# A change to a kernel

A Trainium2 kernel in raw Bass. Each change is traced through the code before it is run; then its result is given, and at the end why.

## The inputs

From the reference program:

~~~python
D_MODEL = 2048
BATCH = 1
SEQ = 256
DEPTH = 1
D_MIX = D_MODEL
D_RWKV = D_MIX // 2
RWKV_HEAD = 64
RWKV_HEADS = D_RWKV // RWKV_HEAD
D_POOL = D_MIX - D_RWKV
POOL_WINDOWS = (2, 4, 8, 16)
N_POOL_GROUPS = len(POOL_WINDOWS)
POOL_GROUP = D_POOL // N_POOL_GROUPS
DECAY_LORA = max(32, int(round(1.8 * D_RWKV ** 0.5 / 32)) * 32)
AAA_LORA = max(32, int(round(1.8 * D_RWKV ** 0.5 / 32)) * 32)
GATE_LORA = max(32, int(round(0.6 * D_RWKV ** 0.8 / 32)) * 32)
RWKV_SPLITS = (D_RWKV, 2 * D_RWKV, 3 * D_RWKV, 3 * D_RWKV + DECAY_LORA, 3 * D_RWKV + DECAY_LORA + AAA_LORA)
N_RWKV_COLS = 3 * D_RWKV + DECAY_LORA + AAA_LORA + GATE_LORA
D_IN = N_RWKV_COLS + D_POOL
D_FF = ((8 * D_MODEL // 3 + 255) // 256) * 256
CONV_WIDTH = 3
N_MOD = 6
RMS_EPS = 1e-6
GN_EPS = 64e-5
L2_EPS = 1e-12
D_CONV = D_MODEL // 2
N_HEADS = 16
N_KV_HEADS = 4
HEAD_DIM = 64
D_ATTN = N_HEADS * HEAD_DIM
D_KV = N_KV_HEADS * HEAD_DIM
WINDOW = 128
BLOCK = 128
ROPE_THETA = 10000.0
EPS = 1e-6
def setup_inputs(seed=0):
    out = dict(first_inputs(seed))
    for name, value in second_inputs(seed + 1).items():
        if name != "x":
            out[name + "_2"] = value
    return out
def setup_inputs(seed=0):
    import zlib
    import numpy as np
    out = dict(_drawn_inputs(seed))
    spreads = {}
    factors = {'a0': 3.887,
     'ln_x_w': 3.633,
     'ln_x_b': 8.0,
     'pool_b': 8.0,
     'conv_b': 7.147,
     'norm_mix_g_2': 2.962,
     'b_gate_2': 8.0,
     'sink_logits_2': 64.0,
     'norm_ffn_g_2': 14.03,
     'ffn_conv_b_2': 13.757,
     'norm_final_g_2': 7.875}
    for name, (base, spread) in spreads.items():
        noise = np.random.default_rng([zlib.crc32(name.encode()), seed]).standard_normal(out[name].shape)
        drawn = base * np.exp(spread * noise) if base else spread * noise
        out[name] = jnp.asarray(drawn.astype(out[name].dtype))
    for name, factor in factors.items():
        out[name] = (out[name] * factor).astype(out[name].dtype)
    return out
~~~

## The kernel

This version passes the check below. Parts that the changes do not touch are left out, as marked.

~~~python
from contextlib import ExitStack
import concourse.bass as bass
from concourse import mybir
ALU = mybir.AluOpType
ACT = mybir.ActivationFunctionType
AX = mybir.AxisListType
F32 = mybir.dt.float32
F32R = mybir.dt.float32r
P = 128
T = 256
DM = 2048
KT = DM // P
HEAD = 64
# ... lines 14 to 20 left out
CH = 64
CHUNK = 2048
HALF = CHUNK // 2
RING = 4
DKT = 15
NGROUP = 4
NQ = 16
NKV = 4
RMS_EPS = 1e-6
GN_EPS = 64e-5
L2_EPS = 1e-12
# ... lines 32 to 35 left out
SEGMENTS = 5
# ... lines 37 to 93 left out
N_CRES = 386
# ... lines 95 to 111 left out
    return HALF_STEPS.index(n) if n in HALF_STEPS else None
# ... lines 113 to 122 left out
FOUR_ORDER = {"wout": (0, 1, 2, 3, 8, 9, 10, 11, 12, 13, 14, 15, 4, 5, 6, 7), "up1": range(KT), "qkv": range(KT), "up2": range(KT)}
def blocks_program(nc, stream, x_in, param_in, lora_in, pool_w_in, pool_inv_in, res_in, wkv_in, att_in, out):
    with ExitStack() as ctx:
        def sb(name, shape, dt=F32):
            return ctx.enter_context(nc.sbuf_tensor(name, shape, dt))
        def sem(name):
            return ctx.enter_context(nc.semaphore(name))
# ... lines 130 to 135 left out
        par = sb("par", [P, N_PARAM])
        res = sb("res", [P, N_CRES])
        mod = sb("mod", [P, 6, KT])
        gs = sb("gs", [P, 2, KT])
        om_mu = sb("om_mu", [P, 27])
        om_ka = sb("om_ka", [P, NR])
        pbs = sb("pbs", [P, NR])
# ... lines 143 to 149 stand in the diff
        joined = sb("joined", [P, 2, T])
        small = sb("small", [P, 32])
        base = -(-nc.sbuf_base // 32) * 32
        end = nc.sbuf_usable_end
# ... lines 154 to 181 left out
        zmat = rec("zmat", [P, 8, CH])
# ... lines 183 to 193 left out
        t2 = rec("t2", [P, 2, T])
        dc = rec("dc", [P, 2, 4])
        cw = rec("cw", [P, N_CWKV])
        kk, bv, t1 = yb[:, 0:2], yb[:, 2:4], ft[:, :]
# ... lines 198 to 205 left out
        qkv = att("qkv", [P, 12, T])
# ... lines 207 to 213 left out
        prob = att("prob", [P, 2, 2, T])
        catt = att("catt", [P, N_CATT])
# ... lines 216 to 221 stand in the diff
        rms_eps = res[:, 384:385]
        gn_eps = res[:, 385:386]
        prodmask = cw[:, 0:256]
        eye = cw[:, 640:704]
        scanmask = cw[:, 704:960]
        cos, sin = catt[:, 0:256], catt[:, 256:512]
# ... lines 228 to 233 stand in the diff
        lora_loaded, wkv_loaded = sem("lora_loaded"), sem("wkv_loaded")
        pool_loaded, att_loaded = sem("pool_loaded"), sem("att_loaded")
        out_stored = sem("out_stored")
        hi_ready, lo_ready, half_used, tile_sum = sem("hi_ready"), sem("lo_ready"), sem("half_used"), sem("tile_sum")
        token_shifted, tapped, opened, gate_ready = sem("token_shifted"), sem("tapped"), sem("opened"), sem("gate_ready")
        ada_used, ada_copied, ada_turned, mod_ready = sem("ada_used"), sem("ada_copied"), sem("ada_turned"), sem("mod_ready")
        crep_ready, derived = sem("crep_ready"), sem("derived")
        sq_ready, ssq_ready, stat_ready, std_ready = sem("sq_ready"), sem("ssq_ready"), sem("stat_ready"), sem("std_ready")
        normed, ahi_ready, a_ready = sem("normed"), sem("ahi_ready"), sem("a_ready")
        xnew = sem("xnew")
        scaled, gated, silu_ready = sem("scaled"), sem("gated"), sem("silu_ready")
# ... lines 245 to 250 stand in the diff
        bonus_in, bonus_sum, bonus_added, prep_done = sem("bonus_in"), sem("bonus_sum"), sem("bonus_added"), sem("prep_done")
        products, products_masked, turned, tok_ready = sem("products"), sem("products_masked"), sem("turned"), sem("tok_ready")
        level_ready, level_z, level_zs, level_t, level_done = (
            sem("level_ready"), sem("level_z"), sem("level_zs"), sem("level_t"), sem("level_done"))
        wide_zero, widened, r_mm, r_ready, u_mm, u_ready = sem("wide_zero"), sem("widened"), sem("r_mm"), sem("r_ready"), sem("u_mm"), sem("u_ready")
        s_mm, s_ready, y_mm, y_ready = sem("s_mm"), sem("s_ready"), sem("y_mm"), sem("y_ready")
        mean_sum, centred, var_in, var_sum, gn_std, gn_out, mixed = (
            sem("mean_sum"), sem("centred"), sem("var_in"), sem("var_sum"), sem("gn_std"), sem("gn_out"), sem("mixed"))
        pool_z, pool_mm, pool_out = sem("pool_z"), sem("pool_mm"), sem("pool_out")
        rot_mm, roped, vt_mm, vt_ready = sem("rot_mm"), sem("roped"), sem("vt_mm"), sem("vt_ready")
        score_mm, masked, shifted, expd, divided = sem("score_mm"), sem("masked"), sem("shifted"), sem("expd"), sem("divided")
        av_mm, av_ready = sem("av_mm"), sem("av_ready")
        kk_half, kk_raw, normed_y, convolved = sem("kk_half"), sem("kk_raw"), sem("normed_y"), sem("convolved")
        yahi_ready, ya_ready, merged = sem("yahi_ready"), sem("ya_ready"), sem("merged")
        pt_mm, pt_ready, o_mm, oahi_ready, oa_ready = sem("pt_mm"), sem("pt_ready"), sem("o_mm"), sem("oahi_ready"), sem("oa_ready")
# ... lines 266 to 280 left out
        def pcol(name, n, count=1):
            return par[:, bass.ds(PCOL[name] + n, count)] if not isinstance(n, int) else par[:, PCOL[name] + n:PCOL[name] + n + count]
        def one(t, n):
            if isinstance(n, int):
                return t[:, n]
            return t[:, bass.ds(n, 1)].rearrange("p o n -> p (o n)")
        def col(t, n):
            return t[:, n:n + 1] if isinstance(n, int) else t[:, bass.ds(n, 1)]
        def flat(t):
            return t.rearrange("p a b -> p (a b)")
# ... lines 291 to 293 left out
        SUMS = ["x0", "x1", "x2", "x4", "x5"]
# ... lines 295 to 298 left out
            def link(ins):
                now["n"] += 1
                ins.then_inc(counter, 1)
                eng.wait_ge(counter, now["n"] + now["per"] * now["i"])
# ... lines 303 to 371 left out
        def _(pe):
# ... lines 373 to 376 left out
            def blocks_product(k, t, blocks, pair, starts, stops, ready=None):
                for n, (b, kt) in enumerate(blocks):
# ... lines 379 to 381 left out
                    last = n == len(blocks) - 1
# ... lines 383 to 409 left out
            def ada_chunk(r, n):
                kt = n % KT
# ... lines 412 to 414 left out
                src = raw[:, r % RING].rearrange("p k n -> p (k n)")
                for g in range(4):
                    mm = nc.tensor.matmul(ada[32 * g:32 * g + 32, :], crep[:, kt], src[:, 512 * g:512 * g + 512],
                                          start=kt == 0, stop=kt == KT - 1, tile_position=(0, 32 * g))
                mm.then_inc(ada_used, 1)
            def ada_turn(n):
                pe.wait_ge(ada_copied, n + 1)
                for b in range(4):
                    mm = nc.tensor.transpose(aux[:, b * P:(b + 1) * P], ada_row[:, b * P:(b + 1) * P], ident)
                mm.then_inc(ada_turned, 1)
# ... lines 425 to 440 stand in the diff
                for kt in range(KT):
                    ada_chunk(KT * v + kt, KT * v + kt)
                if v == 0:
                    ada_turn(0)
                else:
                    pe.wait_ge(mod_ready, 1)
# ... lines 447 to 452 stand in the diff
                if j >= 2:
                    pe.wait_ge(lora_out, 4 * (j - 2) + 4)
                for w, rows in enumerate((slice(0, LORA), slice(LORA, P))):
                    for p in range(2):
                        d = (2 * j + p) * P
                        mm = nc.tensor.matmul(work[2 * (j % 2) + w][:, p * T:(p + 1) * T], lora_w[rows, 0, d:d + P],
                                              lora_x[rows, 0], start=True, stop=True)
                mm.then_inc(lora_mm, 1)
            def lora_gate(j):
                pe.wait_ge(lora_out, 12 if j < 2 else 16)
                for p in range(2):
                    d = (2 * j + p) * P
                    dst = work[j % 4][:, p * T:(p + 1) * T]
# ... lines 466 to 469 left out
            def hold(signal, value):
                pe.wait_ge(signal, value)
                pe.sem_inc(pe_held, 1)
            def products_step(g):
                hold(prep_done, g + 1)
                for m in range(8):
                    q, p, hh = m // 4, m // 2 % 2, m % 2
                    rows = slice(64 * q, 64 * q + 64)
                    for e in range(2):
                        c = 2 * hh + e
                        for w in range(2):
                            dst = work[m // 2][64 * e:64 * e + 64, (m % 2) * 256 + w * 128:(m % 2) * 256 + w * 128 + 128]
                            mm = nc.tensor.matmul(dst, bk[rows, p, w, c * CH:(c + 1) * CH],
                                                  ar[rows, p, c].rearrange("p a t -> p (a t)"), start=True, stop=True,
                                                  tile_position=(64 * q, 64 * e))
                    if m % 2 == 1:
                        mm.then_inc(products, 1)
            def turn_step(g):
                pe.wait_ge(products_masked, 4 * g + 4)
                hold(token_shifted, LORA_CHUNKS + 6 + 6 * g)
                for n in range(12):
                    ph, w = n // 3, n % 3
                    p, hh = ph // 2, ph % 2
                    cols = slice(hh * P, hh * P + P)
                    src = vraw[:, p, cols] if w == 2 else bk[:, p, w, cols]
# ... lines 495 to 529 left out
            def av_step(g):
                hold(level_done, 6 * g + 1)
                for c in range(4):
                    e, heads = rows_of(c)
                    for m, p, q, ph in heads:
                        at = ((c // 2) * 4 + 2 * p + q) * CH
                        mm = nc.tensor.matmul(work[3][e:e + 64, at:at + CH], nb[e:e + 64, m, 2],
                                              tok[e:e + 64, ph, 2, 64 * q:64 * q + 64], start=True, stop=True,
                                              tile_position=(e, e))
                mm.then_inc(av_mm, 1)
            def r_step(g, c):
                hold(s_ready, 3 * g + c)
                e, heads = rows_of(c)
                for m, p, q, ph in heads:
                    rows = slice(64 * q, 64 * q + 64)
# ... lines 545 to 547 left out
            def u_step(g, c):
# ... lines 549 to 554 left out
                for m, p, q, ph in heads:
                    at = (2 * p + q) * CH
                    src = av[e:e + 64, 0, 2 * p + q] if c == 0 else rs[e:e + 64, 2 * p + q]
# ... lines 558 to 560 left out
            def s_step(g, c):
                hold(u_ready, 4 * g + c + 1)
                e, heads = rows_of(c)
                for keys, values, pair in ((1, None, 0), (0, us, 0), (1, None, 1), (0, us, 1)):
                    for m, p, q, ph in heads[2 * pair:2 * pair + 2]:
                        cols = slice(64 * q, 64 * q + 64)
# ... lines 567 to 570 left out
            def y_step(g, c):
# ... lines 572 to 577 left out
                for p in range(2):
# ... lines 579 to 581 left out
                    for values in (None, us):
                        for m, _, q, ph in heads[2 * p:2 * p + 2]:
                            rows = slice(64 * q, 64 * q + 64)
                            dst = work[3][rows, p * T + c * CH:p * T + (c + 1) * CH]
                            lhs = tok[e:e + 64, ph, 2, rows] if values is None else values[e:e + 64, 2 * p + q]
                            mm = nc.tensor.matmul(dst, lhs, nb[e:e + 64, m, 3 if values is None else 1],
                                                  start=values is None and c == 0, stop=values is not None,
                                                  tile_position=(e, 64 * q))
                mm.then_inc(y_mm, 1)
            def head_sum(src):
                return nc.tensor.matmul(aux[:, :], headones, flat(src[:, :]), start=True, stop=True)
            def mean_step(g):
                pe.wait_ge(y_ready, g + 1)
# ... lines 595 to 618 stand in the diff
                        12: (mean_step, ())}
                states = {(7, 1): 0, (9, 0): 1, (10, 1): 2}
                for part, steps in ((0, first), (1, then)):
# ... lines 622 to 632 left out
            def quarter(s, q):
# ... lines 634 to 640 left out
                blocks = [(b, 8 * (h % 2) + b) for b in range(4 * (q % 2), 4 * (q % 2) + 4)]
# ... lines 642 to 644 left out
            def opening():
                for n in range(16):
# ... lines 647 to 652 left out
                    if 5 <= n <= 8:
                        lora_gate(n - 5)
                    ada_chunk(ADA_PLACE[n], ADA0 + n)
                    if n == 6:
                        kk_step(0)
                    if n == 14:
                        bonus_step(0)
            def pool_step(j):
                pe.wait_ge(pool_z, j + 1)
                if j == 0:
# ... lines 663 to 670 left out
            def segment(s):
                last = s == SEGMENTS - 1
                for n in range(16):
                    steps = recurrence_step(n, s - 1)
                    for part in range(2):
                        for q in quarters(s, n, part):
                            quarter(s, q)
                        if part == 1 and n % 2 == 0 and not last:
                            for a in (n, n + 1):
                                ada_chunk(ADA_PLACE[KT * s + a], ADA0 + KT * s + a)
                        next(steps)
                    if n == 2:
                        pe.wait_ge(bonus_added, s)
                        ada_turn(s + 1)
                    if n == 7 and not last:
                        kk_step(s)
                    if n == 14 and not last:
                        bonus_step(s)
                    if 13 <= n and last:
# ... lines 690 to 711 left out
                with pe.Fori(0, 4) as i:
                    body(i)
# ... lines 714 to 725 stand in the diff
            loop("cvb", 12, 2, None)
            pe.wait_ge(att_loaded, 16)
            pe.wait_ge(tile_sum, FIRST_TILE["cvb"])
            for p in range(2):
                mm = nc.tensor.matmul(work[0][:, p * T:(p + 1) * T], rot, qkv[:, 8 + p], start=True, stop=True)
# ... lines 731 to 736 left out
            def attend(n, i, kv):
                j = 4 * kv + i
                if n == 0:
                    pe.wait_ge(roped, j + 2)
                    nc.tensor.matmul(work[0][:, 0:T], rot, one(qkv, 4 * kv + i), start=True, stop=True).then_inc(rot_mm, 1)
# ... lines 742 to 780 left out
            with pe.Fori(0, 4) as i:
                for n in range(8):
                    k = 2 * FIRST_CHUNK["ao"] + n
                    t = FIRST_TILE["ao"] + n
                    tile_wait(t, i, 8)
                    pair = ya2 if n % 2 == 0 else oa2
# ... lines 787 to 798 stand in the diff
            def cut_hi(k, i=0, dh=0, dr=0):
                if isinstance(i, int) and k + dh * i >= 2 * N_WEIGHT_CHUNKS:
# ... lines 801 to 808 left out
                cut_hi(2 * FIRST_CHUNK[phase] + n + 3, i, 2 * body, body if dr is None else dr)
            def done(phase, n, i, body):
# ... lines 811 to 817 stand in the diff
                    act.wait_ge(half_used, READ_BEFORE[fill])
                def four(i):
                    for q in range(4):
                        act.wait_ge(normed, 16 * (f if f == 0 else f - 1 if f < 4 else f - 2) + q + 1 + 4 * i)
                        if shift is None:
                            nc.scalar.activation(one(ahi, 4 * i + q), yb[:, q], ACT.Copy).then_inc(ahi_ready, 1)
# ... lines 824 to 834 left out
            def square(name, ct, i, step, source):
# ... lines 836 to 838 left out
                nc.scalar.activation(ft[:, ct % 2], source, ACT.Square).then_inc(sq_ready, 1)
# ... lines 840 to 870 left out
            def lora_decay(j):
                act.wait_ge(lora_mm, j + 1)
                for w, (dst, bias) in enumerate(((mix, "w0"), (aa, "a0"))):
                    for p in range(2):
                        nc.scalar.activation(dst[:, 2 * j + p], work[2 * (j % 2) + w][:, p * T:(p + 1) * T], ACT.Sigmoid,
                                             bias=pcol(bias, 2 * j + p)).then_inc(lora_out, 1)
            def shifted_tile(s, m):
# ... lines 878 to 881 left out
                dst = (kraw, rraw, vraw)[m // 2][:, m % 2]
# ... lines 883 to 897 left out
            def widen(g, c):
# ... lines 899 to 905 left out
                for q in range(2):
                    rows = slice(64 * q, 64 * q + 64)
                    ins = nc.scalar.activation(wide[rows, :, rows], state[rows, c % 2], ACT.Copy)
                ins.then_inc(widened, 1)
            def variance_in(g):
                act.wait_ge(centred, g + 1)
# ... lines 912 to 918 stand in the diff
                    nc.scalar.activation(t2[:, p], t2[:, p], ACT.Identity, scale=pcol("ln_w", p + 2 * g), bias=pcol("ln_b", p + 2 * g))\
                        .then_inc(normed_y, 1)
            def decay_out(i):
                act.wait_ge(cumulated, i + 1)
                nc.scalar.activation(flat(ep[:]), flat(en[:]), ACT.Exp, scale=-EXP_HALF).then_inc(decays, 1)
                nc.scalar.activation(flat(ea[:]), flat(ea[:]), ACT.Exp, scale=-EXP_HALF).then_inc(decays, 1)
                act.wait_ge(decays, 2 + 3 * i)
                nc.scalar.activation(flat(en[:]), flat(en[:]), ACT.Exp, scale=EXP_HALF).then_inc(decays, 1)
            def square_keys(i):
                act.wait_ge(kk_raw, i + 1)
# ... lines 929 to 935 stand in the diff
                    return
# ... lines 937 to 939 left out
            def pool_outputs(j):
                act.wait_ge(pool_mm, j + 1)
                for d in range(2):
                    nc.scalar.activation(mix[:, NR + 2 * j + d], work[j % 3][:, d * T:(d + 1) * T], ACT.Identity,
                                         scale=pcol("pool_scale", 2 * j + d), bias=pbs[:, 2 * j + d:2 * j + d + 1])\
# ... lines 945 to 947 left out
            def segment(s):
                g, last = s - 1, s == SEGMENTS - 1
# ... lines 950 to 1084 left out
            residual("wout", "x1", True)
            std("x1")
            fill_hi("h2", 3, "up1")
            up("up1", "conv_w", "conv_b", 2, 0)
# ... lines 1089 to 1095 stand in the diff
                lead("qkv", n, 0, 0)
            with act.Fori(0, 2) as i:
                for n in range(24):
                    lead("cvb", n, i, 12)
                    if n % 6 == 5:
                        act.wait_ge(opened, n // 6 + 1 + 4 * i)
                        nc.scalar.activation(one(yahi, n // 6 + 4 * i), ft[:, (n // 6) % 2], ACT.Copy).then_inc(yahi_ready, 1)
            act.wait_ge(vt_mm, 1)
            nc.scalar.activation(flat(vtok[:]), work[1][:, :], ACT.Copy).then_inc(vt_ready, 1)
            def attend(n, i, kv):
                j = 4 * kv + i
                if n == 2:
                    act.wait_ge(shifted, 2 * j + 1)
                    for e in range(2):
                        for b in range(2):
                            nc.scalar.activation(prob[:, e, b], prob[:, e, b], ACT.Exp, bias=small[:, 4 + 2 * e + b:5 + 2 * e + b],
                                                 accum_out=small[:, 12 + 2 * e + b:13 + 2 * e + b]).then_inc(expd, 1)
                    act.wait_ge(shifted, 2 * j + 2)
                    nc.scalar.activation(small[:, 8:12], small[:, 8:12], ACT.Exp).then_inc(expd, 1)
# ... lines 1115 to 1124 left out
            for kv in range(2):
                def body(i, kv=kv):
                    for n in range(8):
                        cut_hi(2 * FIRST_CHUNK["gates"] + 32 * kv + n + 3, i, 8, 4)
                        if n % 2 == 1:
                            j = 16 * kv + n // 2
                            act.wait_ge(tile_sum, FIRST_TILE["gates"] + j + 1 + 4 * i)
                            nc.scalar.activation(one(gates, j + 4 * i), one(gates, j + 4 * i), ACT.Sigmoid,
                                                 bias=pcol("b_gate", j + 4 * i)).then_inc(gate_ready, 1)
# ... lines 1134 to 1151 left out
            for q in range(1, 4, 2):
                act.wait_ge(xnew, KT + q + 1)
                act.dma_start(out[:, 4 * q:4 * q + 4], x[:, 4 * q:4 * q + 4]).then_inc(out_stored, 16)
        @block.vector
        def _(dve):
# ... lines 1157 to 1168 left out
            def join(dst, phase, j, i=0, per=0, four=False):
# ... lines 1170 to 1172 left out
                    dve.wait_ge(half_used, 2 * FIRST_CHUNK[phase] + (j + 1) * HALVES[phase] + HALVES[phase] * per * i)
                halves = tile_bank((phase, j) if four else FIRST_TILE[phase] + j).rearrange("p (h t) -> p t h", h=2)
# ... lines 1175 to 1188 stand in the diff
                    dve.wait_ge(ahi_ready, 16 * f + q + 1 + 4 * i)
                    nc.vector.scalar_tensor_tensor(out=one(alo, q + 4 * i), in0=yb[:, q],
                                                   scalar=0.0 if shift is None else col(mod[:, shift], q + 4 * i),
                                                   in1=one(ahi, q + 4 * i).bitcast(F32), op0=ALU.add, op1=ALU.subtract)\
                        .then_inc(a_ready, 1)
                def four(i):
                    normed_tile(0, i)
                    normed_tile(1, i)
                    for q in range(4):
                        if q < 2:
                            normed_tile(q + 2, i)
                        low_tile(q, i)
                four(0)
                if phase is None:
                    with dve.Fori(1, 4) as i:
                        four(i)
                else:
                    lead(phase, 0, 0, 0)
                    for i in range(1, 4):
                        four(i)
                        for n in {1: (1,), 2: (2, 3), 3: (4, 5, 6, 7)}[i]:
                            lead(phase, n, 0, 0)
# ... lines 1211 to 1215 left out
            def mod_columns(n):
                dve.wait_ge(ada_turned, n + 1)
                src = aux[:, :].rearrange("p (b g r) -> p g b r", b=4, g=4)[:, :, :, 0]
                dst = mod[:, n].rearrange("p (g b) -> p g b", g=4)
                bias = pcol("b_ada", KT * n, KT).rearrange("p (g b) -> p g b", g=4)
# ... lines 1221 to 1241 left out
            def preparation(n, i):
# ... lines 1243 to 1251 left out
                if n == 4 + 2 * late:
                    dve.wait_ge(token_shifted, LORA_CHUNKS + 2 + 6 * i)
                    nc.vector.tensor_scalar(kk[:, 0], kraw[:, 0], pcol("k_k", 2 * i), None, ALU.mult).then_inc(kk_half, 1)
                    dve.wait_ge(kk_half, i + 1)
# ... lines 1256 to 1264 stand in the diff
                    for p in range(2):
                        link(nc.vector.tensor_scalar(t1[:, p], one(aa, p + 2 * i), pcol("k_a", p + 2 * i), col(om_ka, p + 2 * i),
# ... lines 1267 to 1272 stand in the diff
                    link(nc.vector.tensor_tensor(bk[:, :, 0], bk[:, :, 0], en[:], ALU.mult))
                if n == 10 + late:
                    link(nc.vector.scalar_tensor_tensor(out=t1[:, 0], in0=rraw[:, 0], scalar=pcol("r_k", 2 * i), in1=t1[:, 0],
                                                        op0=ALU.mult, op1=ALU.mult))
                    nc.vector.scalar_tensor_tensor(out=t1[:, 1], in0=rraw[:, 1], scalar=pcol("r_k", 2 * i + 1), in1=t1[:, 1],
# ... lines 1278 to 1286 left out
            def bonus_value(i):
                dve.wait_ge(bonus_sum, i + 1)
                dve.wait_ge(token_shifted, LORA_CHUNKS + 6 + 6 * i)
                nc.vector.tensor_tensor(bv, aux[:, :].rearrange("p (a t) -> p a t", a=2), vraw[:], ALU.mult).then_inc(bonus_added, 1)
# ... lines 1291 to 1344 left out
            def y_out(g):
                dve.wait_ge(y_mm, 4 * g + 4)
                nc.vector.tensor_copy(flat(t2[:]), work[3][:, :]).then_inc(y_ready, 1)
            def centre(g):
                dve.wait_ge(mean_sum, g + 1)
                nc.vector.scalar_tensor_tensor(out=flat(t2[:]), in0=aux[:, :], scalar=-1.0 / HEAD, in1=flat(t2[:]), op0=ALU.mult,
# ... lines 1351 to 1358 stand in the diff
                nc.vector.tensor_tensor(kept(mix, 2 * g), t2[:], kept(g_sb, 2 * g), ALU.mult).then_inc(mixed, 1)
            def recurrence(n, g):
# ... lines 1361 to 1387 left out
                    y_out(g)
                    centre(g)
# ... lines 1390 to 1395 stand in the diff
                pooled = m - 6 if s == 0 else m + 2
# ... lines 1397 to 1407 left out
            def segment(s):
                last = s == SEGMENTS - 1
# ... lines 1410 to 1554 left out
            def down(phase, scale):
                def body(i):
                    for j in range(4):
# ... lines 1558 to 1560 left out
                        residual_tile(phase, j, i, scale)
                with dve.Fori(0, 3) as i:
                    enter(i, 0, 4)
                    body(i)
# ... lines 1565 to 1571 stand in the diff
            fill_lo("h2", lambda n: col(gs[:, 1], n), 3, phase="up1")
            up("up1", "conv_w", ((1, 1), (0, 2)), 0)
            nc.vector.memset(eps_sum, RMS_EPS).then_inc(derived, 1)
            nc.vector.memset(eps_twice, RMS_EPS * RMS_EPS).then_inc(derived, 1)
            link(nc.vector.tensor_tensor(gs[:, 0], pcol("norm_f_g", 0, KT), pcol("norm_mix_g", 0, KT), ALU.mult))
            dve.wait_ge(derived, 5)
# ... lines 1578 to 1586 stand in the diff
                    for j in (2 * n - 16, 2 * n - 15):
                        join(qkv[:, j], "qkv", j, four=True)
                if n % 2 == 1:
                    join(qkv[:, n // 2], "qkv", n // 2)
                scaled_x("norm_f_g", n - 8)
            with dve.Fori(0, 2) as i:
                enter(i, 0, 12)
                for n in range(24):
# ... lines 1595 to 1600 left out
                    if n % 6 == 3:
# ... lines 1602 to 1606 left out
                        nc.vector.scalar_tensor_tensor(out=yb[:, 2, 0:T - 1], in0=yb[:, 1, 1:T], scalar=pcol("conv_a_w", cvj + 2),
                                                       in1=yb[:, 2, 0:T - 1], op0=ALU.mult, op1=ALU.add).then_inc(convolved, 1)
# ... lines 1609 to 1677 left out
            with dve.Fori(0, 4) as i:
                enter(i, 0, 8)
                for n in range(8):
# ... lines 1681 to 1683 left out
                    part = (n // 2) % 2
# ... lines 1685 to 1688 left out
                    if n % 2 == 1:
                        nc.vector.tensor_tensor(ft[:, part], yb[:, 2 * part], yb[:, 2 * part + 1], ALU.add).then_inc(merged, 1)
                        dve.wait_ge(ahi_ready, 16 * FILLS.index("gmix") + n // 2 + 1 + 4 * i)
                        nc.vector.tensor_tensor(one(alo, ct), ft[:, part], one(ahi, ct).bitcast(F32), ALU.subtract).then_inc(a_ready, 1)
                leave(0, 4)
            residual("mix", None)
            reciprocal_std("x4")
            fill_lo("u2", lambda n: pcol("norm_ffn_g", n), None, phase="up2")
            up("up2", "conv2_w", ((0, 1), (2, -1)), 1)
            down("down2", None)
            reciprocal_std("x5")
# ... lines 1700 to 1706 stand in the diff
            def sum_squares(name):
                s = SUMS.index(name)
                if s:
                    pool.wait_ge(stat_ready, s)
                if name == "x2":
                    link(nc.gpsimd.memset(wssq[:], 0.0))
                nc.gpsimd.memset(ssq[:], 0.0).then_inc(ssq_ready, 1)
                def add(q, i):
                    pool.wait_ge(sq_ready, 16 * s + q + 1 + 2 * i)
# ... lines 1716 to 1718 left out
                    nc.gpsimd.tensor_tensor(ssq[:], ssq[:], ft[:, q], ALU.add).then_inc(ssq_ready, 1)
# ... lines 1720 to 1741 left out
            for j in range(NPOOL):
# ... lines 1743 to 1746 left out
                src, dst = pad_a, pad_b
                for level in range(j + 1):
                    step = 1 << level
                    link(nc.gpsimd.tensor_tensor(dst[:, :, 16:16 + T], src[:, :, 16:16 + T], src[:, :, 16 - step:16 + T - step], ALU.add))
                    src, dst = dst, src
# ... lines 1752 to 1771 left out
        part = t[:, :, DKT * c:DKT * c + DKT]
# ... lines 1773 to 1783 left out
    res = np.concatenate([np.eye(128), np.ones((128, 128)), p // 64 == j // 64, np.full((128, 1), RMS_EPS),
                          np.full((128, 1), GN_EPS)], 1).astype(f)
# ... lines 1786 to 1814 left out
    ada = a["w_ada"][0].reshape(KT, 128, 6, DM).transpose(2, 0, 1, 3).reshape(6 * KT, 128, DM)
    order = [h for j in range(NR) for h in ((j, j + 4) if j < 4 else (j + 4, j + 8))]
    cols = np.concatenate([np.arange(64 * h, 64 * h + 64) for h in order])
# ... lines 1818 to 1869 left out
    res, wkv, att, inv = _constants()
# ... lines 1871 to 1881 left out
~~~

## The check

Each version is built for the chip and then run in the instruction-level simulator with its race detector on. The run must end, and the outputs must be finite and agree with the reference within bounds. A version can fail by a data race, a semaphore race, a deadlock, NaN or inf, wrong values, a read of memory that it has not written, or a refusal by the build. The simulator fills memory that was never written with NaN and refuses most reads of bytes that still belong to an earlier tile.

## Change 1, to the kernel above

~~~diff
--- before.py
+++ after.py
@@ -143,7 +143,6 @@
         crep = sb("crep", [P, KT, 32])
         ada_row = sb("ada_row", [P, 512])
         ssq = sb("ssq", [P, T])
-        rstd = sb("rstd", [P, T])
         wssq = sb("wssq", [P, T])
         yb = sb("yb", [P, 4, T])
         ft = sb("ft", [P, 2, T])
@@ -216,6 +215,8 @@
         pt = yb
         eps_sum = joined[:, 0, 0:P]
         eps_twice = small[:, 24:25]
+        row_norm, twice_norm, key_cols, group_cols = small[:, 26:28], small[:, 28:30], small[:, 0:8], small[:, 8:16]
+        head_pair = res[:, 256:384].rearrange("p (h d) -> p h d", h=2)[:, :, 0]
         ident = res[:, 0:128]
         ones = res[:, 128:256]
         headones = res[:, 256:384]
@@ -228,6 +229,7 @@
         rot, band = catt[:, 512:640], catt[:, 640:1152]
         bank = [ctx.enter_context(nc.psum_tensor(f"bank{n}", [P, 512], F32)) for n in range(8)]
         aux, ada = bank[2], bank[3]
+        rstd, rstd_twice = aux[:, T:2 * T], ada[:, T:2 * T]
         work = bank[4:8]
         raw_full = [sem(f"raw_full{n}") for n in range(RING)]
         x_loaded, par_loaded, res_loaded = sem("x_loaded"), sem("par_loaded"), sem("res_loaded")
@@ -245,6 +247,9 @@
         ffhi_ready, ff_ready = sem("ffhi_ready"), sem("ff_ready")
         dve_chain, pool_chain = sem("dve_chain"), sem("pool_chain")
         twice_ready, twice_std, constants, weighed = sem("twice_ready"), sem("twice_std"), sem("constants"), sem("weighed")
+        kk_cols, kk_wide, kk_scaled = sem("kk_cols"), sem("kk_wide"), sem("kk_scaled")
+        gn_cols, gn_wide = sem("gn_cols"), sem("gn_wide")
+        rows_ready, rows_wide, twice_rows, twice_wide = sem("rows_ready"), sem("rows_wide"), sem("twice_rows"), sem("twice_wide")
         pe_held, pool_held = sem("pe_held"), sem("pool_held")
         lora_act, lora_mm, lora_out = sem("lora_act"), sem("lora_mm"), sem("lora_out")
         cumulated, decays, kk_sq, kk_sum, kk_norm = sem("cumulated"), sem("decays"), sem("kk_sq"), sem("kk_sum"), sem("kk_norm")
@@ -425,16 +430,34 @@
             def stat(name):
                 n = SUMS.index(name)
                 pe.wait_ge(ssq_ready, 16 * (n + 1))
+                blocks = (slice(0, P), slice(P, 2 * P))
+                def token_sums(dst, src, column, starts, stops):
+                    for b, rows in enumerate(blocks):
+                        mm = nc.tensor.matmul(dst[:, b:b + 1], src[:, rows], column, start=starts and b == 0, stop=stops)
+                    return mm
+                one_col, eps_col = ones[:, 0:1], eps_sum[:, 0:1]
                 if name == "x2":
                     pe.wait_ge(constants, 1)
-                    nc.tensor.matmul(ada[:, 0:T], ones, wssq[:], start=True, stop=False)
-                    nc.tensor.matmul(ada[:, 0:T], eps_sum, ssq[:], start=False, stop=False)
+                    token_sums(ada, wssq, one_col, True, False)
+                    token_sums(ada, ssq, eps_col, False, False)
+                    token_sums(aux, ssq, one_col, True, False)
                     pe.wait_ge(sq_ready, 16 * (n + 1))
-                    nc.tensor.matmul(ada[:, 0:T], ones, yb[:, 1], start=False, stop=False)
-                    nc.tensor.matmul(ada[:, 0:T], eps_sum, ft[:, 1], start=False, stop=True).then_inc(twice_ready, 1)
-                nc.tensor.matmul(aux[:, 0:T], ones, ssq[:], start=True, stop=False)
-                pe.wait_ge(sq_ready, 16 * (n + 1))
-                nc.tensor.matmul(aux[:, 0:T], ones, ft[:, 1], start=False, stop=True).then_inc(stat_ready, 1)
+                    token_sums(ada, yb[:, 1], one_col, False, False)
+                    token_sums(ada, ft[:, 1], eps_col, False, True).then_inc(twice_ready, 1)
+                else:
+                    token_sums(aux, ssq, one_col, True, False)
+                    pe.wait_ge(sq_ready, 16 * (n + 1))
+                token_sums(aux, ft[:, 1], one_col, False, True).then_inc(stat_ready, 1)
+            def spread(dst, cols, signal):
+                for b in range(2):
+                    mm = nc.tensor.matmul(dst[:, b * P:(b + 1) * P], cols[:, b:b + 1].to_broadcast([P, P]), ident, start=True, stop=True)
+                mm.then_inc(signal, 1)
+            def spread_norm(name):
+                if name == "x2":
+                    pe.wait_ge(twice_rows, 1)
+                    spread(rstd_twice, twice_norm, twice_wide)
+                pe.wait_ge(rows_ready, SUMS.index(name) + 1)
+                spread(rstd, row_norm, rows_wide)
             pe.wait_ge(res_loaded, 16)
             pe.wait_ge(crep_ready, 1)
             for v in range(2):
@@ -447,6 +470,7 @@
                     ada_turn(1)
             pe.wait_ge(mod_ready, 2)
             stat("x0")
+            spread_norm("x0")
             for n in range(2 * LORA_CHUNKS):
                 full_half("lora", n, 0, 0, "h1")
             def lora_decay(j):
@@ -595,24 +619,39 @@
                 if g == NGROUP - 1:
                     pe.wait_ge(mod_ready, 6)
                 else:
-                    pe.wait_ge(kk_norm, g + 2)
+                    pe.wait_ge(kk_scaled, g + 2)
                 head_sum(t2).then_inc(mean_sum, 1)
+            def head_columns(src):
+                for j in range(4):
+                    mm = nc.tensor.matmul(aux[:, 2 * j:2 * j + 2], src[:, j * P:(j + 1) * P], head_pair, start=True, stop=True)
+                return mm
+            def spread_heads(cols):
+                for j in range(4):
+                    mm = nc.tensor.matmul(aux[:, j * P:(j + 1) * P], cols[:, 2 * j:2 * j + 2].unsqueeze(2).to_broadcast([P, 2, HEAD]), ident,
+                                          start=True, stop=True)
+                return mm
             def var_step(g):
                 pe.wait_ge(var_in, g + 1)
-                head_sum(zmat).then_inc(var_sum, 1)
+                head_columns(flat(zmat[:])).then_inc(var_sum, 1)
+            def var_spread(g):
+                pe.wait_ge(gn_cols, g + 1)
+                spread_heads(group_cols).then_inc(gn_wide, 1)
+            def kk_spread(i):
+                pe.wait_ge(kk_cols, i + 1)
+                spread_heads(key_cols).then_inc(kk_wide, 1)
             def kk_step(i):
                 pe.wait_ge(kk_sq, i + 1)
                 pe.wait_ge(mod_ready, i + 2)
-                head_sum(t2).then_inc(kk_sum, 1)
+                head_columns(flat(t2[:])).then_inc(kk_sum, 1)
             def bonus_step(i):
                 pe.wait_ge(bonus_in, i + 1)
                 if i:
-                    pe.wait_ge(gn_std, i)
+                    pe.wait_ge(gn_out, i)
                 head_sum(t1).then_inc(bonus_sum, 1)
             def recurrence_step(n, g):
                 first = {0: (products_step, ()), 1: (z_step, (0,)), 2: (t_step, (1,)), 3: (t_step, (2,)),
                          4: (t_step, (3,)), 5: (t_step, (4,)), 6: (t_step, (5,)), 7: (u_step, (0,)),
-                         8: (r_step, (1,)), 10: (u_step, (2,)), 11: (r_step, (3,)), 13: (var_step, ())}
+                         8: (r_step, (1,)), 10: (u_step, (2,)), 11: (r_step, (3,)), 13: (var_step, ()), 14: (var_spread, ())}
                 between = {3: av_step}
                 then = {0: (turn_step, ()), 1: (z_step, (1,)), 2: (z_step, (2,)), 3: (z_step, (3,)), 4: (z_step, (4,)),
                         5: (z_step, (5,)), 8: (u_step, (1,)), 9: (r_step, (2,)), 11: (u_step, (3,)),
@@ -714,12 +753,14 @@
             first_four("wout", "mixed")
             loop("wout", 4, 4, None, 1)
             stat("x1")
+            spread_norm("x1")
             first_four("up1", "h2")
             for n in range(8):
                 full_half("up1", n, 1, 4, free=n < 4)
             loop("up1", 4, 22, None, 2)
             down("down1", 0)
             stat("x2")
+            spread_norm("x2")
             first_four("qkv", "u1")
             for n in range(8, 24):
                 full_half("qkv", n, 0, 0, free=n < 12)
@@ -787,12 +828,14 @@
                     product(k, i, 8, t, [(b, b) for b in range(8)], pair, True, True)
             loop("mix", 4, 4, "gmix")
             stat("x4")
+            spread_norm("x4")
             first_four("up2", "u2")
             for n in range(8):
                 full_half("up2", n, 1, 4, free=n < 4)
             loop("up2", 4, 22, None, 2)
             down("down2", 1)
             stat("x5")
+            spread_norm("x5")
         SCALED = {"lora": 0, "wkv": 3, "up1": 3 + 6 * NGROUP, "up2": 3 + 6 * NGROUP + 2 * NF}
         @block.scalar
         def _(act):
@@ -811,7 +854,7 @@
                 act.wait_ge(half_used, 2 * FIRST_CHUNK[phase] + n + 1 + 2 * body * i)
             def std(name):
                 act.wait_ge(stat_ready, SUMS.index(name) + 1)
-                nc.scalar.activation(rstd[:], aux[:, 0:T], ACT.Sqrt, bias=rms_eps, scale=1.0 / DM).then_inc(std_ready, 1)
+                nc.scalar.activation(row_norm, aux[:, 0:2], ACT.Sqrt, bias=rms_eps, scale=1.0 / DM).then_inc(std_ready, 1)
             def fill_hi(fill, shift, phase=None):
                 f = FILLS.index(fill)
                 if READ_BEFORE[fill]:
@@ -912,7 +955,7 @@
                 nc.scalar.activation(flat(zmat[:]), flat(t2[:]), ACT.Square).then_inc(var_in, 1)
             def group_std(g):
                 act.wait_ge(var_sum, g + 1)
-                nc.scalar.activation(flat(zmat[:]), aux[:, :], ACT.Sqrt, bias=gn_eps, scale=1.0 / HEAD).then_inc(gn_std, 1)
+                nc.scalar.activation(group_cols, aux[:, 0:8], ACT.Sqrt, bias=gn_eps, scale=1.0 / HEAD).then_inc(gn_std, 1)
             def group_affine(g):
                 act.wait_ge(gn_out, 1 + g)
                 for p in range(2):
@@ -929,7 +972,7 @@
                 nc.scalar.activation(flat(t2[:]), flat(kk), ACT.Square).then_inc(kk_sq, 1)
             def key_norm(i):
                 act.wait_ge(kk_sum, i + 1)
-                nc.scalar.activation(flat(t2[:]), aux[:, :], ACT.Sqrt).then_inc(kk_norm, 1)
+                nc.scalar.activation(key_cols, aux[:, 0:8], ACT.Sqrt).then_inc(kk_norm, 1)
             def high_parts(s, n):
                 h = half_started(s, n)
                 if h is None or (h % 2 and s and s < SEGMENTS - 1):
@@ -1089,7 +1132,7 @@
             down("down1", "x2")
             act.dma_start(catt[:], att_in).then_inc(att_loaded, 16)
             act.wait_ge(twice_ready, 1)
-            nc.scalar.activation(wssq[:], ada[:, 0:T], ACT.Sqrt, bias=eps_twice, scale=1.0 / DM).then_inc(twice_std, 1)
+            nc.scalar.activation(twice_norm, ada[:, 0:2], ACT.Sqrt, bias=eps_twice, scale=1.0 / DM).then_inc(twice_std, 1)
             std("x2")
             fill_hi("u1", None, "qkv")
             for n in range(8, 24):
@@ -1175,14 +1218,15 @@
                 nc.vector.tensor_reduce(dst, halves, AX.X, ALU.add).then_inc(tile_sum, 1)
             def reciprocal_std(name):
                 dve.wait_ge(std_ready, SUMS.index(name) + 1)
-                link(nc.vector.reciprocal(rstd[:], rstd[:]))
+                nc.vector.reciprocal(row_norm, row_norm).then_inc(rows_ready, 1)
+                dve.wait_ge(rows_wide, SUMS.index(name) + 1)
             def fill_lo(fill, scale, shift, rstd=rstd, phase=None):
                 f = FILLS.index(fill)
                 u = f if f == 0 else f - 1 if f < 4 else f - 2
                 def normed_tile(q, i):
                     if not (isinstance(i, int) and i == 0):
                         dve.wait_ge(a_ready, 16 * f + q + 1 + 4 * i - 4)
-                    nc.vector.scalar_tensor_tensor(out=yb[:, q], in0=one(x, q + 4 * i), scalar=scale(q + 4 * i), in1=rstd[:],
+                    nc.vector.scalar_tensor_tensor(out=yb[:, q], in0=one(x, q + 4 * i), scalar=scale(q + 4 * i), in1=rstd,
                                                    op0=ALU.mult, op1=ALU.mult).then_inc(normed, 1)
                 def low_tile(q, i):
                     dve.wait_ge(normed, 16 * u + q + 1 + 4 * i)
@@ -1256,9 +1300,8 @@
                     nc.vector.tensor_scalar(kk[:, 1], kraw[:, 1], pcol("k_k", 2 * i + 1), None, ALU.mult).then_inc(kk_raw, 1)
                 if n == 7 + 2 * late:
                     dve.wait_ge(kk_norm, i + 1)
-                    link(nc.vector.tensor_scalar(t2[:], t2[:], L2_EPS, None, ALU.max))
-                    link(nc.vector.reciprocal(t2[:], t2[:]))
-                    link(nc.vector.tensor_tensor(kk, kk, t2[:], ALU.mult))
+                    link(nc.vector.tensor_scalar(key_cols, key_cols, L2_EPS, None, ALU.max))
+                    nc.vector.reciprocal(key_cols, key_cols).then_inc(kk_cols, 1)
                 if n == 8:
                     if i == 0:
                         dve.wait_ge(lora_out, 16)
@@ -1267,6 +1310,9 @@
                                                      ALU.mult, ALU.add))
                     link(nc.vector.tensor_tensor(t1, t1, kraw[:], ALU.mult))
                 if n == 9 + late:
+                    dve.wait_ge(kk_wide, i + 1)
+                    nc.vector.tensor_tensor(kk, kk, aux[:, :].rearrange("p (a t) -> p a t", a=2), ALU.mult).then_inc(kk_scaled, 1)
+                    dve.wait_ge(kk_scaled, i + 1)
                     dve.wait_ge(decays, 3 * i + 3)
                     link(nc.vector.tensor_tensor(bk[:, :, 1], t1, en[:], ALU.mult))
                     link(nc.vector.tensor_tensor(bk[:, :, 0], kk, kept(aa, 2 * i), ALU.mult))
@@ -1351,8 +1397,10 @@
                                                op1=ALU.add).then_inc(centred, 1)
             def normalise(g):
                 dve.wait_ge(gn_std, g + 1)
-                link(nc.vector.reciprocal(zmat[:], zmat[:]))
-                nc.vector.tensor_tensor(flat(t2[:]), flat(t2[:]), flat(zmat[:]), ALU.mult).then_inc(gn_out, 1)
+                nc.vector.reciprocal(group_cols, group_cols).then_inc(gn_cols, 1)
+            def scale_group(g):
+                dve.wait_ge(gn_wide, g + 1)
+                nc.vector.tensor_tensor(flat(t2[:]), flat(t2[:]), aux[:, :], ALU.mult).then_inc(gn_out, 1)
             def finish_group(g):
                 dve.wait_ge(normed_y, 2 * g + 2)
                 link(nc.vector.tensor_tensor(t2[:], t2[:], bv, ALU.add))
@@ -1390,6 +1438,8 @@
                 if n == 13:
                     normalise(g)
                 if n == 14:
+                    scale_group(g)
+                if n == (14 if g == NGROUP - 1 else 15):
                     finish_group(g)
             def joined_tile(s, m):
                 t = FIRST_TILE["wkv"] + wkv_tile(s, m)
@@ -1565,7 +1615,7 @@
                     leave(0, 3)
                 body(3)
             def scaled_x(name, kt):
-                nc.vector.scalar_tensor_tensor(out=x[:, kt], in0=x[:, kt], scalar=pcol(name, kt), in1=rstd[:],
+                nc.vector.scalar_tensor_tensor(out=x[:, kt], in0=x[:, kt], scalar=pcol(name, kt), in1=rstd,
                                                op0=ALU.mult, op1=ALU.mult).then_inc(xnew, 1)
             residual("wout", 2, True)
             reciprocal_std("x1")
@@ -1578,9 +1628,12 @@
             dve.sem_inc(constants, 1)
             down("down1", 5)
             dve.wait_ge(twice_std, 1)
-            link(nc.vector.reciprocal(wssq[:], wssq[:]))
-            fill_lo("u1", lambda n: col(gs[:, 0], n), None, wssq, "qkv")
-            reciprocal_std("x2")
+            nc.vector.reciprocal(twice_norm, twice_norm).then_inc(twice_rows, 1)
+            dve.wait_ge(std_ready, SUMS.index("x2") + 1)
+            nc.vector.reciprocal(row_norm, row_norm).then_inc(rows_ready, 1)
+            dve.wait_ge(twice_wide, 1)
+            fill_lo("u1", lambda n: col(gs[:, 0], n), None, rstd_twice, "qkv")
+            dve.wait_ge(rows_wide, SUMS.index("x2") + 1)
             for n in range(8, 24):
                 lead("qkv", n, 0, 0)
                 if n < 10:
@@ -1700,7 +1753,7 @@
             dve.wait_ge(weighed, KT)
             for q in range(4):
                 nc.vector.tensor_tensor(x[:, 4 * q:4 * q + 4], x[:, 4 * q:4 * q + 4],
-                                        rstd[:].unsqueeze(1).to_broadcast([P, 4, T]), ALU.mult).then_inc(xnew, 1)
+                                        rstd.unsqueeze(1).to_broadcast([P, 4, T]), ALU.mult).then_inc(xnew, 1)
         @block.gpsimd
         def _(pool):
             link, enter, leave = make_chain(pool, pool_chain)
~~~

### Trace

1. The diff in order.
 - Allocation: SBUF `rstd` [P,256] is dropped.
 - Views: `row_norm` = small 26:28, `twice_norm` = small 28:30, `key_cols` = small 0:8, `group_cols` = small 8:16. `head_pair` is two strided columns of `headones`.
 - PSUM views: `rstd` = bank 2 columns 256:512, `rstd_twice` = bank 3 columns 256:512.
 - Nine new semaphores: `kk_cols`, `kk_wide`, `kk_scaled`, `gn_cols`, `gn_wide`, `rows_ready`, `rows_wide`, `twice_rows`, `twice_wide`.
 - PE: `stat` forms two token columns instead of 256 wide; `spread` and `spread_norm` are added and called after each `stat`. `mean_step` waits on `kk_scaled`, and `bonus_step` on `gn_out`. `head_columns`, `spread_heads`, `var_spread` and `kk_spread` are added. The `first` dictionary gets entry 14.
 - ACT: `std`, `group_std`, `key_norm` and the twice root write columns of `small`.
 - DVE: reciprocals work on columns, then wait for the wide copies. `kk` is scaled from `aux` at `n == 9 + late`. `scale_group` is added, and `finish_group` moves to 14 or 15. The u1 fill reads `rstd_twice`.

2. Shapes of the row norm. `token_sums` has stationary `src[:, rows]` [128,128] and moving `ones[:, 0:1]`, so column b of `aux` holds sums for tokens 128b to 128b+127. `spread` has stationary `cols[:, b:b+1].to_broadcast([P, P])` and moving `ident`: out[m,n] = sum over k of cols[k,b]·ident[k,n] = cols[n,b]. Every partition gets token 128b+n at column 128b+n, which is the old layout.

3. Does `start=starts and b == 0` lose a column? For b=0 the flag clears bank 2's bits and overwrites column 0. For b=1 it is false, the bit of column 1 is clear, and the PSUM page of the Trainium skill says such a write overwrites. The second round adds to both. In x2 the bank 3 group and the bank 2 group are open together but in different banks, so neither clears the other's bits. In `spread`, start on b=1 clears bits but leaves the data of b=0.

4. Does the x0 chain move? PE: `stat("x0")` raises `stat_ready` to 1. ACT: `std` writes `row_norm` and raises `std_ready` to 1. DVE: `reciprocal_std` waits for 1 and raises `rows_ready` to 1. PE: `spread_norm("x0")` waits for `rows_ready` 1, then raises `rows_wide` to 1, which DVE awaits. Each link has its writer, and the ACT read of `aux[:, 0:2]` is over before PE writes columns 256:512. DVE's `scalar_tensor_tensor` takes `x` from SBUF and `rstd` from PSUM, one PSUM tensor input, which is legal.

5. x2: `twice_ready`, `twice_std`, `twice_rows` and `twice_wide` each go to 1, in that order. PE waits for `twice_rows` first, and DVE raises it before it waits for `std_ready` 3. ACT issues the twice root before `std("x2")`, and both inputs come from PE instructions issued before `spread_norm`. No cycle. DVE then reads bank 3 while PE may write bank 2: different banks.

6. The group norm. `var_step(g)` at n=13 writes `aux[:, 0:8]` and raises `var_sum`. `group_std` writes `group_cols`. `normalise` raises `gn_cols` to g+1. `var_spread` is entered as `14: (var_spread, ())`, waits for `gn_cols` g+1 and raises `gn_wide`. `scale_group` waits for `gn_wide` g+1. Layout: `aux[:, 2j:2j+2]` has tokens on partitions and two heads as columns. Spreading through `[P, 2, HEAD]` puts head 0 on output partitions 0–63 and head 1 on 64–127. The transposition is right and each semaphore has a reachable producer.

7. The key norm, i=0. PE: `kk_step(0)` at opening n=6 writes `aux[:, 0:8]` and raises `kk_sum` to 1. ACT: `key_norm(0)` writes `key_cols` and raises `kk_norm` to 1. DVE at `n == 7 + 2 * late`: max, reciprocal, `kk_cols` to 1. DVE at `n == 9 + late`: `dve.wait_ge(kk_wide, i + 1)`, that is 1. Who raises `kk_wide`? The only increment is `spread_heads(key_cols).then_inc(kk_wide, 1)`, inside `def kk_spread(i)`.

8. Is `kk_spread` called? The name is introduced by this diff, so unchanged lines, the left-out ones included, cannot call it unless the old code already had that name; any added call must be a plus line. The plus lines on PE are: the `stat`/`spread` block, five `spread_norm` calls, the norm-step hunk and the changed line of `first`. `first` gained only `var_spread`. `opening` after the change still reads `if n == 6: kk_step(0)` and then `if n == 14: bonus_step(0)`. `segment` still reads `if n == 7 and not last: kk_step(s)` and `if n == 14 and not last: bonus_step(s)`. No plus line names `kk_spread` except its `def`. By contrast `var_spread` has both a definition and a dictionary entry.

9. Could something else satisfy the wait? `kk_wide` is a new semaphore, starting with no increments, and no other line uses `then_inc(kk_wide, ...)` or `sem_inc(kk_wide, ...)`. Its value stays 0 for the whole run, and DVE needs 1 in group 0.

10. What stops behind it? DVE never reaches the `kk` multiply, so `kk_scaled` stays 0. It never finishes the `n == 10 + late` stage that prepares `t1` for the bonus sum. PE cannot get past `bonus_step(0)` at opening n=14, whose `pe.wait_ge(bonus_in, 1)` has no satisfied producer, nor past `products_step(0)`, which holds on `prep_done` 1. ACT then runs out of DVE results. The left-out lines decide which wait each engine shows, not whether DVE passes.

11. Anything met earlier? Before this point `aux` was last written wide by `spread_norm("x0")`; `kk_step(0)` writes columns 0:8 after `kk_sq` 1, which needs tiles that contract all 16 normed tiles, so the DVE reads of `rstd` are over. The broadcast stationary operand has step 0 in a free dimension and keeps dim 0 as the partitions; the Trainium skill does not say it is refused. SBUF shrinks by 1 KiB per partition.

12. Weighing: the row norm and group norm handshakes close, and the key norm handshake lacks its PE half. The wait on `kk_wide` is unconditional in group 0 and holds on every schedule, ahead of any value reaching the output. A refusal of the step-0 operand by the build is the only thing that could come sooner, and nothing printed supports it. The forecast is a hang with DVE stopped at `kk_wide >= 1`.

Verdict before the run: it deadlocks (chance of passing: 2 in 100).

### Result

The version was refused by the build.

~~~text
AssertionError: matmul: the stationary operand (lhsT) lowers to [[32, 128], [1, 2], [0, 64]], which must be a [K, M] pattern with exactly one free dimension (got 3 dims including the partition dim); slice or rearrange lhsT so its free dims merge (the compiler back end: "RHS AP can only have one free dimension")
  line 720, in segment: next(steps)
  line 663, in recurrence_step: step(g, *more)
  line 638, in var_spread: spread_heads(group_cols).then_inc(gn_wide, 1)
  line 630, in spread_heads: mm = nc.tensor.matmul(aux[:, j * P:(j + 1) * P], cols[:, 2 * j:2 * j + 2].unsqueeze(2).to_broadcast([P, 2, HEAD]), ident,
~~~

## Trying a fix

The message refuses the stationary operand in spread_heads, reached from var_spread(g) (lines 638 and 630 of the full failing file). Row step 32 and 128 partitions are small; [1, 2] is the two head columns and [0, 64] the repeat over HEAD. Steps 1 and 0 cannot merge, while exactly one free dimension is allowed. The added unsqueeze(2).to_broadcast([P, 2, HEAD]) caused it. The repair needs each column repeated alone: one matmul per head, writing 64 output partitions at column tile 64 * h. This keeps the columns and needs no wide buffer. The spread function's [P, P] broadcast has one free dimension. spread_heads(key_cols) shares the cure, but kk_spread is never called, as step 8 found; it needs calls after kk_cols and before DVE's kk_wide wait.

~~~diff
--- before.py
+++ after.py
@@ -628,6 +628,8 @@
             def spread_heads(cols):
                 for j in range(4):
-                    mm = nc.tensor.matmul(aux[:, j * P:(j + 1) * P], cols[:, 2 * j:2 * j + 2].unsqueeze(2).to_broadcast([P, 2, HEAD]), ident,
-                                          start=True, stop=True)
+                    for h in range(2):
+                        mm = nc.tensor.matmul(aux[64 * h:64 * h + 64, j * P:(j + 1) * P],
+                                              cols[:, 2 * j + h:2 * j + h + 1].to_broadcast([P, HEAD]), ident,
+                                              start=True, stop=True, tile_position=(0, 64 * h))
                 return mm
             def var_step(g):
@@ -695,4 +697,6 @@
                     if n == 6:
                         kk_step(0)
+                    if n == 8:
+                        kk_spread(0)
                     if n == 14:
                         bonus_step(0)
@@ -724,4 +728,6 @@
                     if n == 7 and not last:
                         kk_step(s)
+                    if n == 9 and not last:
+                        kk_spread(s)
                     if n == 14 and not last:
                         bonus_step(s)
~~~

Each stationary operand becomes one zero-step run of 64, and its eight matmuls cover both partition halves of all four token-column blocks. The new calls give kk_wide its four increments. In the opening, step 8 lies between DVE's steps 7 and 9; later, the end of step 9 likely lies between 9 and 10. The main risks are a left-out wait that closes a cycle there, and a bank 2 or 3 write by a left-out line while DVE still reads rstd. Chance of passing: 66 in 100.

The patched version stopped with an error in the simulator.

~~~text
RuntimeError: I-767: start=False matmul into bank2 outside an open accumulation group in that PSUM bank (none started, already stopped, or the data belongs to another group): missing start=True?
~~~

### A second try, on top of the first

The build refusal is gone, so the first cause held; the new fault was hidden behind it. Among the change's lines, only token_sums accumulates into bank2 (aux). With starts true, b=0 opens a group at column 0, while column 1 gets start=False and no start of its own. In the last round b=0 has stop=True, then b=1 issues start=False after that stop. Step 3 checked written-bits, not group boundaries. The message does not say which of the two it met, nor which row norm. The repair finishes one column's start-to-stop group before opening the next, so all its terms must be ready first. The x2 sums in ada have the same slip; their four terms are regrouped too. Moving sq_ready above the sums supplies the ordering, and both completion signals stay on final matmuls.

~~~diff
--- before.py
+++ after.py
@@ -432,21 +432,15 @@
                 pe.wait_ge(ssq_ready, 16 * (n + 1))
                 blocks = (slice(0, P), slice(P, 2 * P))
-                def token_sums(dst, src, column, starts, stops):
+                def token_sums(dst, terms):
                     for b, rows in enumerate(blocks):
-                        mm = nc.tensor.matmul(dst[:, b:b + 1], src[:, rows], column, start=starts and b == 0, stop=stops)
+                        for k, (src, column) in enumerate(terms):
+                            mm = nc.tensor.matmul(dst[:, b:b + 1], src[:, rows], column, start=k == 0, stop=k == len(terms) - 1)
                     return mm
                 one_col, eps_col = ones[:, 0:1], eps_sum[:, 0:1]
+                pe.wait_ge(sq_ready, 16 * (n + 1))
                 if name == "x2":
                     pe.wait_ge(constants, 1)
-                    token_sums(ada, wssq, one_col, True, False)
-                    token_sums(ada, ssq, eps_col, False, False)
-                    token_sums(aux, ssq, one_col, True, False)
-                    pe.wait_ge(sq_ready, 16 * (n + 1))
-                    token_sums(ada, yb[:, 1], one_col, False, False)
-                    token_sums(ada, ft[:, 1], eps_col, False, True).then_inc(twice_ready, 1)
-                else:
-                    token_sums(aux, ssq, one_col, True, False)
-                    pe.wait_ge(sq_ready, 16 * (n + 1))
-                token_sums(aux, ft[:, 1], one_col, False, True).then_inc(stat_ready, 1)
+                    token_sums(ada, ((wssq, one_col), (ssq, eps_col), (yb[:, 1], one_col), (ft[:, 1], eps_col))).then_inc(twice_ready, 1)
+                token_sums(aux, ((ssq, one_col), (ft[:, 1], one_col))).then_inc(stat_ready, 1)
             def spread(dst, cols, signal):
                 for b in range(2):
~~~

Each column now has one start, only its own terms, and one stop: two matmuls per column in bank 2 and four in bank 3 for x2. A later start clears bits but keeps the finished column's data. The earlier sq_ready wait adds no cycle, since the old code needed that count before raising stat_ready. The placement of kk_spread and the lifetime of rstd in bank 2 remain the main risks, because they rest on left-out lines. Chance of passing: 72 in 100.

The patched version passed the check.

The run confirms that the build takes the per-head operands, that the groups satisfy the simulator and that the run ends; the patched version was not run on a chip. The patch cures the faults for the check. It gives up the overlap of the `ssq` sums with the last squares, by waiting for `sq_ready` first. The second try said that all terms of a column must be ready first, which is more than the groups need: the `ssq` term of the first column could still be issued before that wait, since its group may stay open across it. The two calls of `kk_spread` were run only together, and placing the later one after step 9 was a guess at left-out lines. That no left-out line writes `rstd` or `rstd_twice` in banks 2 and 3 too early also rests on the run, not on printed code.

## Why change 1 failed

Two free dims of more than one element each merge only if the outer step equals the inner step times the inner count. Here that product is 0 · 64 = 0 and the outer step is 1. That lhsT must have exactly one free dimension is stated by the build's message. Before the change the head sums used `headones` as a plain stationary operand, and the roots were taken at full width, so no column had to be spread.

The simulator's rule met here is about groups: each of these matmuls with `start=False` must find a group that is still open in its PSUM bank. The old `stat` met it with one start and one stop per bank over all 256 columns. The written-bits alone would not have spoiled the values: by the PSUM page of the Trainium skill, the start of `b == 0` clears the bits of the whole bank, so column 1 is first overwritten and then added to, as step 3 reasoned.

On a chip. The build refuses this version, so no program exists and nothing reaches a chip.

The trace in hindsight. Step 6 closed on the mathematics of `[P, 2, HEAD]` without lowering the operand to steps and counts. Step 11 then spoke of one broadcast operand with "step 0 in a free dimension". That describes `spread` but not `spread_heads`, which has a step 1 dim as well. It asked whether step 0 is allowed, when the number of free dims decided. The one-dim rule itself is stated only by the message. Step 12 carried the error on: it granted that a refusal by the build could come sooner, but asked only about step 0 and forecast a run-time fault.

Step 3 reasoned soundly about the written-bits, yet it did not ask which group was open when `b == 1` issued `start=False`. The simulator asks that too, and the first try's run stopped there.

Steps 7 to 9 found a further fault that the code supports: `kk_wide` is awaited and `kk_spread` is never called. The hang itself was not run. The patched version does not have it, since it calls `kk_spread(0)` under `if n == 8:` and `kk_spread(s)` under `if n == 9 and not last:`.

To carry over. When a change gives a matmul a broadcast stationary operand, write out its step and count pairs and check that the free dims merge into one. Do this before tracing semaphores, because a refusal by the build comes before any hang. When it splits an accumulation into separate matmuls per column of one PSUM bank, check also that every `start=False` matmul finds a group still open in that bank; giving each column its own start and stopping it before the next one starts does that.
